# A change to a kernel

A Trainium2 kernel in raw Bass. Each change is traced through the code before it is run; then its result is given, and at the end why.

## The inputs

From the reference program:

~~~python
D_MODEL = 1024
BATCH = 1
SEQ = 512
DEPTH = 1
D_INNER = D_MODEL
M_WIDTH = D_INNER // 2
M_HEADS = 4
M_HEAD_DIM = M_WIDTH // M_HEADS
H_WIDTH = D_INNER - M_WIDTH
H_GROUPS = 8
HYENA_ORDER = 2
N_DIR = 2
CHUNK = 128
FILTER_EMB = 33
FILTER_HIDDEN = 64
N_SIN = 3
DECAY_TARGET = 1e-2
FAST_DECAY_PCT = 0.3
SLOW_DECAY_PCT = 1.5
D_FF = 4 * D_MODEL
N_GATE = 2 * N_DIR * M_HEADS
EPS = 1e-6
OFF_MQ = 0
OFF_MK = OFF_MQ + M_WIDTH
OFF_HV = OFF_MK + M_WIDTH
OFF_HX1 = OFF_HV + H_WIDTH
OFF_HX2 = OFF_HX1 + H_WIDTH
N_CONV = OFF_HX2 + H_WIDTH
OFF_MV = N_CONV
OFF_MO = OFF_MV + M_WIDTH
OFF_GATE = OFF_MO + M_WIDTH
N_IN = OFF_GATE + N_GATE
CHUNK_2 = 64
HEAD_DIM = 64
POOL_WINDOWS = (2, 4, 8, 16)
POOL_WIDTH = D_MODEL // 4
POOL_GROUP = POOL_WIDTH // len(POOL_WINDOWS)
DSA_WIDTH = 3 * D_MODEL // 8
DSA_HEADS = DSA_WIDTH // HEAD_DIM
FOX_WIDTH = 3 * D_MODEL // 8
FOX_HEADS = FOX_WIDTH // HEAD_DIM
MIX_WIDTH = POOL_WIDTH + DSA_WIDTH + FOX_WIDTH
IDX_HEADS = 8
IDX_DIM = 32
def setup_inputs(seed=0):
    out = dict(first_inputs(seed))
    for name, value in second_inputs(seed + 1).items():
        if name != "x":
            out[name + "_2"] = value
    return out
def setup_inputs(seed=0):
    import zlib
    import numpy as np
    out = dict(_drawn_inputs(seed))
    spreads = {}
    factors = {'norm_g_2': 8.0, 'pool_scale_2': 4.036, 'fox_bf_2': 2.813, 'final_g_2': 2.805}
    for name, (base, spread) in spreads.items():
        noise = np.random.default_rng([zlib.crc32(name.encode()), seed]).standard_normal(out[name].shape)
        drawn = base * np.exp(spread * noise) if base else spread * noise
        out[name] = __import__('jax').numpy.asarray(drawn.astype(out[name].dtype))
    for name, factor in factors.items():
        out[name] = (out[name] * factor).astype(out[name].dtype)
    return out
~~~

## The kernel

This version passes the check below. Parts that the changes do not touch are left out, as marked.

~~~python
from contextlib import ExitStack
import numpy as np
import concourse.bass as bass
from concourse import mybir
F32 = mybir.dt.float32
ALU = mybir.AluOpType
ACT = mybir.ActivationFunctionType
AX_X = mybir.AxisListType.X
P = 128
S = 512
NT = S // P
D = 1024
ND = D // P
HALF = D // 2
MH = 4
ND2 = 2 * MH
NCONV = 5 * HALF
NCT = NCONV // P
# ... lines 19 to 36 left out
NEG = -1e30
# ... lines 38 to 41 left out
TWO_PI_LO = 2 * np.pi - 6.28125
PI = float(np.nextafter(np.float32(np.pi), np.float32(0)))
ROW_CONV_W, ROW_CONV_B = 0, 3 * NCT
ROW_MIX_PRE = ROW_CONV_B + NCT
ROW_MLP_PRE = ROW_MIX_PRE + ND
ROW_MLSTM_W = ROW_MLP_PRE + ND
ROW_HYENA_W = ROW_MLSTM_W + MH
ROW_NORM2 = ROW_HYENA_W + MH
ROW_POOL = ROW_NORM2 + ND
# ... lines 51 to 85 left out
CHANNELS = {"out0": [("yT", j) for j in range(ND)],
# ... lines 87 to 90 left out
def psum_order():
# ... lines 92 to 99 left out
    def begin(h):
        return [("s", h)] + [(what, h, d) for d in range(2) for what in ("bc", "up")]
    def end(h):
        return [(what, h, d) + m for d in range(2) for what, m in (("in", ()), ("nd", (0,)), ("nd", (1,)))]
    o = [("cols",)] + norm(0)[:4] + [("fcols",), ("f", 0)] + norm(0)[4:] + [("f", 1), ("gate",), ("f", 2)] + group("hv")
    o += [("ft", q, t, d) for q in range(2) for t in range(NT) for d in range(2)]
    o += [("K", q, c, f, odd) for q in range(2) for c in range(2) for f in range(NF) for odd in range(2)]
# ... lines 107 to 114 stand in the diff
    o += [("ix", i, h) for i in range(1, NT) for h in range(IH)]
    for g in ("fq", "fk", "fg", "fv"):
        o += group(g)
    for n, (kind, h) in enumerate(HEADS):
# ... lines 119 to 132 left out
def bank_table():
    order = psum_order()
    assert len(set(order)) == len(order)
    return {name: (n % 8, n // 8) for n, name in enumerate(order)}
def constants():
    f32 = np.float32
    n = np.concatenate([np.arange(0, S, 2), np.arange(1, S, 2)])
    ang = np.pi * (((2 * np.arange(S // 2)[None, :] + 1) * n[:, None]) % (4 * S)) / (2 * S)
    dft = np.stack([np.cos(ang), np.sin(ang)]).astype(f32)
    bands = (EMB - 1) // 2
    t = np.linspace(0.0, 1.0, S, dtype=f32)[:, None]
    turn = (f32(2.0 * np.pi) * np.arange(S, dtype=f32)[:, None] / f32(S)).astype(f32)
    fr = np.linspace(1e-4, bands - 1, bands, dtype=f32)[None, :]
    z = np.concatenate([t, np.cos(fr * turn), -np.sin(fr * turn)], axis=-1).astype(f32)
    lo, hi = np.log(1e-2) / 1.5, np.log(1e-2) / 0.3
    deltas = np.abs(np.linspace(lo, hi, HALF, dtype=f32))
    window = (np.exp(-t * deltas[None, :]) / S).astype(f32)[n]
# ... lines 150 to 156 stand in the diff
    rows = np.zeros((ND2, S + ND2 + 2), f32)
    rows[:, 0:S] = np.arange(S) % P != 0
    rows[:, S:S + ND2] = np.eye(ND2)
    rows[:MH, -2] = 1
    rows[MH:, -1] = 1
    return {
        "c_dft_in": dft, "c_dft_out": np.ascontiguousarray(dft.transpose(0, 2, 1)),
        "c_z": np.ascontiguousarray(z[n].T), "c_window": window, "c_window_b": window_b,
        "c_masks": masks, "c_inv_count": inv_count, "c_rows": rows,
    }
def build_program(nc, a, out):
    BANK = bank_table()
    with ExitStack() as ctx:
        def sb(name, shape):
            return ctx.enter_context(nc.sbuf_tensor(name, shape, F32))
        def sem(name):
            return ctx.enter_context(nc.semaphore(name))
# ... lines 174 to 181 stand in the diff
        rows_c = sb("rows_c", [ND2, S + ND2 + 2])
        chunk_reset = rows_c[:, 0:S]
        ident8 = rows_c[:, S:S + ND2]
        is_f, is_b = rows_c[:, S + ND2:S + ND2 + 1], rows_c[:, S + ND2 + 1:]
        gbias = sb("gbias", [ND2, 2])
        fbias = sb("fbias", [AH, 1])
        ones8 = sb("ones8", [ND2, P])
        one_col = sb("one_col", [P, 1])
        minus_half = sb("minus_half", [P, NT * HG])
        sumsq = sb("sumsq", [P, 6, 2, NT])
        rstd = sb("rstd", [P, 6, NT])
        sumsq_h, rstd_h = sb("sumsq_h", [P, NT * HG]), sb("rstd_h", [P, NT * HG])
        sumsq_m, rstd_m = sb("sumsq_m", [P, MH, NT]), sb("rstd_m", [P, MH, NT])
        gcol = sb("gcol", [P, 4, NT, ND2])
        decay = sb("decay", [P, ND2, NT])
        m_start = sb("m_start", [ND2, NT + 1])
        dec8 = sb("dec8", [ND2, NT])
        dblk = sb("dblk", [ND2, ND2, NT])
        den = sb("den", [P, 2, NT])
        gate_w = sb("gate_w", [P, ND, 16])
        gate_w2 = sb("gate_w2", [P, ND, GF + ND2])
        iw = sb("iw", [P, NT, IH])
        top8 = sb("top8", [P, 8])
        smax = sb("smax", [P, 3, NT])
        ssum = sb("ssum", [P, 3, NT])
        pool_w = sb("pool_w", [P, 2, P])
        main_kb = 136.25
        main = sb("main", [P, int(main_kb * 256)])
        def at(kb, *shape, parts=P):
            n = int(np.prod(shape))
            o = int(round(kb * 256))
            assert o + n <= main_kb * 256, (kb, shape)
            v = main[0:parts, o:o + n]
            if len(shape) == 2:
                v = v.rearrange("p (a b) -> p a b", b=shape[1])
            if len(shape) == 3:
                v = v.rearrange("p (a b c) -> p a b c", b=shape[1], c=shape[2])
            return v
# ... lines 220 to 240 left out
        qT, kT = at(80, MH, S), at(88, MH, S)
        ktok = at(96, MH, NT, P)
        v1 = at(104, NT, MH * (P + 1)).rearrange("p t (h c) -> p t h c", h=MH)
        o_gate = x[:, 0:2, :].rearrange("p a b -> p (a b)").rearrange("p (t c) -> p t c", t=NT)
        hm = at(0, NT, HALF)
        x_rows = x[0:ND2, 2:4, :].rearrange("p a b -> p (a b)").rearrange("p (t c) -> p t c", c=S)
# ... lines 247 to 253 stand in the diff
        inter = [at(kb + 10.5, NT, P + 1) for kb in (112.25, 32)]
        nd = [at(kb + 12.75, NT, P + 1) for kb in (112.25, 32)]
        sq_h, sq_m = at(16, NT, HALF), at(24, NT, HALF)
# ... lines 257 to 274 left out
        wik = at(128, ND, P)
        inv_count = at(128, 2, S)
        ps = [ctx.enter_context(nc.psum_tensor(f"bank{n}", [P, 512], F32)) for n in range(8)]
        bank_full = [sem(f"bank_full{n}") for n in range(8)]
        bank_free = [sem(f"bank_free{n}") for n in range(8)]
        slot_loaded = [sem(f"slot_loaded{n}") for n in range(NSLOT)]
        mlp_loaded = [sem(f"mlp_loaded{n}") for n in range(2)]
        (ld_cols, ld_masks, ld_fcols, ld_filter, ld_filt_w4, ld_window, ld_dft, ld_rows, ld_gate, ld_fb, ld_mix_post,
         ld_mlp_post, ld_final, ld_pool, ld_count, stored) = (sem("ld_" + n) for n in (
             "cols masks fcols filter filt_w4 window dft rows gate fb mix_post mlp_post final pool count stored").split())
        dve_step, act_step, pool_step = sem("dve_step"), sem("act_step"), sem("pool_step")
        consts_set, v1_ones = sem("consts_set"), sem("v1_ones")
        ld_x = [sem(f"ld_x{t}") for t in range(NT)]
        sumsq_ready = [sem(f"sumsq_ready{s}") for s in range(6)]
        rstd_ready = [sem(f"rstd_ready{s}") for s in range(6)]
        rstd_h_ready, rstd_m_ready = sem("rstd_h_ready"), sem("rstd_m_ready")
        mix_ready, x_ready, xn_ready = sem("mix_ready"), sem("x_ready"), sem("xn_ready")
        sin_arg_ready, hidden_ready, taps_ready = (sem(n) for n in "sin_arg_ready hidden_ready taps_ready".split())
        conv_bias_ready, q_ready, k_silu, k_ready = (sem(n) for n in "conv_bias_ready q_ready k_silu k_ready".split())
        minus_ready, mirror_ready, spec_ready, skip_ready, long_ready = (
# ... lines 295 to 303 stand in the diff
        fgate_abs, fsoft_ready, nf_ready = sem("fgate_abs"), sem("fsoft_ready"), sem("nf_ready")
        smax_ready, prob_ready, og_ready = (sem(n) for n in "smax_ready prob_ready og_ready".split())
        win_ready, pool_w_ready = sem("win_ready"), sem("pool_w_ready")
        out_ready = sem("out_ready")
        def full(eng, name):
            b, k = BANK[name]
            eng.wait_ge(bank_full[b], k + 1)
            return ps[b]
        def free(ins, name):
            return ins.then_inc(bank_free[BANK[name][0]], 1)
        def taken(eng, name):
            b, k = BANK[name]
            eng.wait_ge(bank_free[b], k + 1)
        def stepper(eng, step):
            count = [0]
            def done(ins):
                count[0] += 1
                ins.then_inc(step, 1)
                eng.wait_ge(step, count[0])
# ... lines 323 to 330 left out
        group_at = {g: n for n, g in enumerate(GROUP_ORDER)}
        block = ctx.enter_context(nc.Block())
        @block.sync
        def _(sp):
# ... lines 335 to 345 left out
            sp.dma_start(masks[:, :, :], a["c_masks"].rearrange("m p n -> p m n")).then_inc(ld_masks, 16)
# ... lines 347 to 370 left out
            for kind in range(2):
                for d in range(2):
                    o = (2 * d + kind) * MH
                    sp.dma_start(gbias[d * MH:(d + 1) * MH, kind:kind + 1],
                                 a["b_gates"][o:o + MH].rearrange("(r o) -> r o", o=1)).then_inc(ld_rows, 16)
# ... lines 376 to 385 left out
            sp.wait_ge(gated, MH)
# ... lines 387 to 429 left out
        def _(pe):
            order = psum_order()
            at_tile = [0]
            def tile(name):
                assert order[at_tile[0]] == name, (order[at_tile[0]], name)
                at_tile[0] += 1
                b, k = BANK[name]
                if k:
                    pe.wait_ge(bank_free[b], k)
                return ps[b]
            def made(ins, name):
                ins.then_inc(bank_full[BANK[name][0]], 1)
# ... lines 442 to 521 left out
            for q in range(2):
                for t in range(NT):
                    for d in range(2):
                        j = 2 * d + q
                        made(pe.matmul(tile(("ft", q, t, d))[:, :], hidden[:, t * P:(t + 1) * P],
                                       filt_w4[:, j * HALF:(j + 1) * HALF], start=True, stop=True), ("ft", q, t, d))
            def transform(name, c, f, odd, source):
# ... lines 529 to 532 left out
                made(mm, name)
# ... lines 534 to 540 left out
            def turn_conv(lo):
                for n in range(lo, lo + 4):
                    taken(pe, ("cv", n))
                    o = tile(("cvT", n))
                    for t in range(NT):
                        src = conv[n].rearrange("p (m two) -> p two m", two=2)[:, t // NF, (t % NF) * P:(t % NF + 1) * P]
                        mm = pe.transpose(o[:, t * P:(t + 1) * P], src, ident)
                    made(mm, ("cvT", n))
# ... lines 549 to 563 left out
            def back(q):
                pe.wait_ge(spec_ready, NF * (q + 1))
                for t in range(NT):
# ... lines 567 to 572 left out
                    made(mm, ("y", q, t))
# ... lines 574 to 577 left out
            o = tile(("gcol",))
            for n, row in enumerate((r_i, r_a, r_b, r_lf)):
                for c in range(NT):
                    k = (n * NT + c) * ND2
                    mm = pe.transpose(o[:, k:k + ND2], row[:, c * P:(c + 1) * P], ident8)
            made(mm, ("gcol",))
            pe.wait_ge(dblk_ready, 1)
            made(pe.matmul(tile(("decay",))[:, 0:ND2 * NT], ones8[:, :], dblk[:, :, :].rearrange("k r c -> k (r c)"),
                           start=True, stop=True), ("decay",))
            def turn_keys(h):
                o = tile(("kt", h))
                pe.wait_ge(k_ready, h + 1)
                for c in range(NT):
                    mm = pe.transpose(o[:, c * P:(c + 1) * P], kT[:, h, c * P:(c + 1) * P], ident)
                made(mm, ("kt", h))
            def head_begin(h):
                o = tile(("s", h))
                pe.wait_ge(q_ready, h + 1)
                for c in range(NT):
                    cs = slice(c * P, (c + 1) * P)
                    mm = pe.matmul(o[:, cs], kT[:, h, cs], qT[:, h, cs], start=True, stop=True)
# ... lines 599 to 605 stand in the diff
                        taken(pe, ("mv", t))
                    for c in range(3):
                        n = c if d == 0 else NT - 1 - c
                        mm = pe.matmul(o[:, c * (P + 1):(c + 1) * (P + 1)], kw[h % 2][d][c], v1[:, n, h, :], start=True, stop=True)
                    made(mm, ("up", h, d))
            def head_end(h):
                for d in range(2):
                    o = tile(("in", h, d))
                    taken(pe, ("up", h, d))
                    for c in range(1, NT):
                        n = c if d == 0 else NT - 1 - c
                        mm = pe.matmul(o[:, (c - 1) * (P + 1):c * (P + 1)], qT[:, h, n * P:(n + 1) * P], state[h % 2][d][:, c - 1, :],
                                       start=True, stop=True)
                    made(mm, ("in", h, d))
                    pe.wait_ge(p_ready, 2 * h + d + 1)
                    for m in range(2):
                        o = tile(("nd", h, d, m))
                        for j in range(2):
                            n = 2 * m + j
                            mm = pe.matmul(o[:, j * (P + 1):(j + 1) * (P + 1)], wts[h % 2][d][:, n, :], v1[:, n, h, :],
                                           start=True, stop=True)
                        made(mm, ("nd", h, d, m))
            def turn_out(j):
                if j < MH:
                    pe.wait_ge(yn_m_ready, j + 1)
                else:
                    pe.wait_ge(yn_h_ready, NT)
                source = hm if j < MH else sig[2]
                o = tile(("yT", j))
                for t in range(NT):
                    mm = pe.transpose(o[:, t * P:(t + 1) * P], source[:, t, (j % MH) * P:(j % MH + 1) * P], ident)
                made(mm, ("yT", j))
            turn_keys(0)
            project("mv")
            head_begin(0)
# ... lines 641 to 644 left out
            head_begin(1)
            turn_keys(2)
            head_end(0)
# ... lines 648 to 657 stand in the diff
            begin_early("out0", (4, 5, 6, 7, 0, 1))
            for j in (2, 3):
                turn_out(j)
# ... lines 661 to 667 left out
            with pe.Fori(0, NFF // 8) as i:
                for j in range(8):
# ... lines 670 to 673 left out
                    w = mlp_slot[j // 4].rearrange("p (k n) -> p k n", k=ND)
                    for k in range(ND):
                        mm = pe.matmul(ps[b][:, :], w[:, k, (j % 4) * P:(j % 4 + 1) * P], xT[:, k, :],
                                       start=(k == 0), stop=(k == ND - 1))
                    mm.then_inc(bank_full[b], 1)
            down = [tile(("ff2", n)) for n in range(2 * NT)]
            for g in range(NFF // 4):
# ... lines 681 to 685 left out
                for j, n in tiles:
# ... lines 687 to 690 left out
                    if f == NFF - 1:
                        made(mm, ("ff2", n))
# ... lines 693 to 700 left out
            for i in range(1, NT):
                for h in range(IH):
                    o = tile(("ix", i, h))
                    r = ID * (h % 4)
                    made(pe.matmul(o[:, 0:(i + 1) * P], iqT[r:r + ID, h // 4, i * P:(i + 1) * P],
# ... lines 706 to 708 left out
            def scores(kind, h):
                if kind == "f":
                    pe.wait_ge(nf_ready, 1)
                    made(pe.matmul(tile(("nF", h))[:, :], ident8[0:AH, h:h + 1].broadcast_to([AH, P]), f_n, start=True, stop=True), ("nF", h))
# ... lines 713 to 717 left out
                for i in range(NT):
# ... lines 719 to 721 left out
                    if kind == "f":
                        mm = pe.matmul(o[:, i * P:(i + 1) * P], ident, causal, start=False, stop=True)
                    made(mm, (kind + "s", h, i))
            def values(n, kind, h):
                pr, pt = prob[n % 3], probT[n % 2]
                at0 = 0
                for i in range(NT):
                    o = tile((kind + "T", h, i))
                    pe.wait_ge(prob_ready, NT * n + i + 1)
                    for s in range(i + 1):
                        mm = pe.transpose(o[:, s * P:(s + 1) * P], pr[:, (at0 + s) * P:(at0 + s + 1) * P], ident)
                    made(mm, (kind + "T", h, i))
# ... lines 734 to 773 left out
        def _(ac):
# ... lines 775 to 789 left out
            def normed(s, t):
                _, n, xn = NORMS[s]
                ac.wait_ge(rstd_ready[n], t + 1)
                ac.activation(xn[:, t, :], x[:, t, :], ACT.Copy, scale=rstd[:, n, t:t + 1]).then_inc(xn_ready, 1)
# ... lines 794 to 805 left out
            def conv_bias(n):
# ... lines 807 to 811 left out
                ac.activation(conv[n], full(ac, name)[:, :], ACT.Identity, bias=scol(ROW_CONV_B + n),
                              scale=scol(ROW_CONV_W + NCT + n)).then_inc(conv_bias_ready, 1)
            def take_turned(n):
# ... lines 815 to 817 left out
                free(ac.activation(sig[q][:, :, j * P:(j + 1) * P],
                                   full(ac, name)[:, :].rearrange("p (t c) -> p t c", t=NT), ACT.Copy), name)
# ... lines 820 to 830 left out
            def take_even(o, name):
                free(ac.activation(o, full(ac, name)[:, :], ACT.Copy), name)
# ... lines 833 to 847 left out
            done(ac.activation(r_a, r_a, ACT.Exp, scale=-1.0))
            ac.activation(r_a, r_a, ACT.Ln, bias=one_col[0:ND2, :]).then_inc(softplus_ready, 1)
# ... lines 850 to 854 left out
            ac.activation(r_den, r_den, ACT.Exp, scale=-1.0).then_inc(exps_ready, 1)
            ac.activation(r_in, r_in, ACT.Exp).then_inc(exps_ready, 1)
            ac.activation(r_w, r_w, ACT.Exp).then_inc(exps_ready, 1)
            ac.activation(dec8[:, :], dec8[:, :], ACT.Exp).then_inc(exps_ready, 1)
# ... lines 859 to 869 left out
                else:
                    ac.activation(kT[:, n - 4, :], conv[n], ACT.Silu).then_inc(k_silu, 1)
            def take_keys(h):
# ... lines 873 to 882 stand in the diff
                    o = full(ac, name)
                    if d or h >= 2:
                        for m in range(2):
                            taken(ac, ("nd", h, 0, m) if d else ("nd", h - 2, 1, m))
                    for c in range(1, NT):
                        n = c if d == 0 else NT - 1 - c
                        i = ac.activation(inter[h % 2][:, n, :], o[:, (c - 1) * (P + 1):c * (P + 1)], ACT.Copy,
                                          scale=gcol[:, 2, n, d * MH + h:d * MH + h + 1])
                    free(i, name)
            def take_out(j):
                name = ("yT", j)
                row = ROW_MLSTM_W + j if j < MH else ROW_HYENA_W + j - MH
                o = full(ac, name)[:, :]
                to = xT[:, j, :]
                if j >= MH:
                    o = o.rearrange("p (two m) -> p two m", two=2)
                    to = to.rearrange("p (m two) -> p two m", two=2)
                free(ac.activation(to, o, ACT.Copy, scale=scol(row)), name)
            take_keys(0)
            ac.wait_ge(v1_ones, 1)
            for t in range(NT):
                name = ("mv", t)
                free(ac.activation(v1[:, t, :, 0:P], full(ac, name)[:, :].rearrange("p (h c) -> p h c", h=MH), ACT.Copy), name)
            head_begin(0)
# ... lines 907 to 909 left out
            for t in range(NT):
                name = ("mo", t)
                free(ac.activation(o_gate[:, t, :], full(ac, name)[:, :], ACT.Sigmoid), name)
            head_begin(1)
            take_keys(2)
            head_end(0)
# ... lines 916 to 929 stand in the diff
            renew(1, lambda t: [(1, ("mx01", t))])
            first = [BANK[("ff1", f)] for f in range(8)]
            with ac.Fori(0, NFF // 8) as i:
# ... lines 933 to 938 left out
            for j in range(2):
                name = ("iq", j)
                free(ac.activation(iqT[:, j, :], full(ac, name)[:, :], ACT.Copy), name)
            name = ("ik", 0)
            free(ac.activation(ikT, full(ac, name)[:, :], ACT.Copy), name)
            n = 0
            for i in range(1, NT):
                for h in range(IH):
# ... lines 947 to 950 left out
                    free(ac.activation(rdot[n % 2][:, 0:(i + 1) * P], o[:, 0:(i + 1) * P], ACT.Relu), name)
                    n += 1
            def take(g):
                for name, kind, _, _ in GROUPS[g][3]:
                    o = full(ac, name)
                    what, j = name
                    if what in ("fq", "dq"):
                        i = ac.activation(qkT[what][:, j, :], o[:, :], ACT.Copy, scale=HD ** -0.5)
                    elif what in ("fk", "dk"):
                        i = ac.activation(qkT[what][:, j, :], o[:, :], ACT.Copy)
                    elif what in ("fv", "dv"):
                        i = ac.activation(vtok[what[0]][:, j, :], o[:, 0:AW], ACT.Copy)
                    elif what in ("fg", "dg"):
                        i = ac.activation(gtok[what[0]][:, j, :], o[:, 0:AW], ACT.Silu)
                    elif what == "pv":
                        i = ac.activation(pvT[:, j, :], o[:, :], ACT.Copy)
# ... lines 967 to 970 left out
                    free(i, name)
# ... lines 972 to 975 left out
            done(ac.activation(f_a, f_a, ACT.Exp, scale=-1.0))
            ac.activation(f_a, f_a, ACT.Ln, bias=one_col[0:AH, :]).then_inc(fsoft_ready, 1)
            take("fv")
            def forget_rows(n, h):
# ... lines 980 to 982 left out
                free(ac.activation(nf_bc[n % 2], full(ac, name)[:, :], ACT.Copy), name)
            def exps(n, kind, h):
                ac.wait_ge(smax_ready, n + 1)
                at0 = 0
                for i in range(NT):
                    w = (i + 1) * P
                    p = prob[n % 3][:, at0 * P:at0 * P + w]
                    ac.activation(p, p, ACT.Exp, bias=smax[:, n % 3, i:i + 1], accum_out=ssum[:, n % 3, i:i + 1])\
                      .then_inc(prob_ready, 1)
                    at0 += i + 1
            def take_probs(n, kind, h):
                at0 = 0
                for i in range(NT):
# ... lines 996 to 1000 left out
                    free(ac.activation(probT[n % 2][:, at0:at0 + i + 1, :],
                                       o[:, 0:(i + 1) * P].rearrange("p (s c) -> p s c", s=i + 1), ACT.Copy), name)
                    at0 += i + 1
            for n, (kind, h) in enumerate(HEADS):
# ... lines 1005 to 1021 left out
        def _(ve):
# ... lines 1023 to 1090 left out
            def products(q, f):
                n = NF * q + f
                up, um, sp, sm = wave
                for c, (plus, minus) in enumerate(((up, um), (sp, sm))):
# ... lines 1095 to 1102 left out
                    free(ve.tensor_tensor(plus, plus, o, ALU.add), odd)
# ... lines 1104 to 1108 left out
                done(ve.tensor_tensor(wave_tmp[0], up, k1, ALU.mult))
                ve.tensor_tensor(k1, sp, k1, ALU.mult)
                done(ve.tensor_tensor(up, up, k0, ALU.mult))
                ve.tensor_tensor(k0, sp, k0, ALU.mult)
                done(ve.tensor_tensor(k1, k1, up, ALU.add))
# ... lines 1114 to 1120 left out
            def long_conv(q, t):
# ... lines 1122 to 1127 left out
                free(ve.tensor_tensor(z, full(ve, name)[:, :], z, ALU.add), name)
                taken(ve, name)
                ve.tensor_tensor(g, z, g, ALU.mult).then_inc(long_ready, 1)
            def unflip(o, i):
                done(ve.tensor_scalar(o, i, is_f, None, ALU.mult))
                return ve.scalar_tensor_tensor(out=o, in0=i[:, ::-1], scalar=is_b, in1=o, op0=ALU.mult, op1=ALU.add)
# ... lines 1134 to 1138 left out
            done(unflip(r_lf, r_f))
# ... lines 1140 to 1144 left out
            done(ve.tensor_tensor_scan(r_b, chunk_reset, r_lf, 0.0, ALU.mult, ALU.add))
            done(ve.tensor_tensor(r_e, r_e, r_b, ALU.subtract))
            done(ve.memset(m_start[:, :], 0.0))
            for c in range(NT):
# ... lines 1149 to 1151 left out
                done(ve.tensor_tensor(m_start[:, c + 1:c + 2], r_m[:, last], r_b[:, last], ALU.add))
            m_last = chunks(r_m)[:, :, P - 1:P]
            ve.tensor_tensor(r_den, r_m, r_b, ALU.add)
            ve.tensor_tensor(chunks(r_in), m_start[:, 0:NT].rearrange("k (c o) -> k c o", o=1).broadcast_to([ND2, NT, P]),
                             chunks(r_m), ALU.subtract)
            ve.tensor_tensor(chunks(r_w), chunks(r_e), m_last.broadcast_to([ND2, NT, P]), ALU.subtract)
# ... lines 1158 to 1164 left out
            done(unflip(r_f, r_m))
# ... lines 1166 to 1168 left out
            ve.tensor_tensor(dblk[:, :, :], dec8[:, :].rearrange("k (o c) -> k o c", o=1).broadcast_to([ND2, ND2, NT]),
                             ident8.rearrange("k (r o) -> k r o", o=1).broadcast_to([ND2, ND2, NT]), ALU.mult)\
# ... lines 1171 to 1177 left out
            name = ("gcol",)
            free(ve.tensor_copy(gcol[:, :, :, :].rearrange("p a c r -> p (a c r)"),
                                full(ve, name)[:, 0:4 * NT * ND2]), name)
            name = ("decay",)
            free(ve.tensor_copy(decay[:, :, :].rearrange("p r c -> p (r c)"), full(ve, name)[:, 0:ND2 * NT]), name)
# ... lines 1183 to 1222 stand in the diff
                    taken(ve, ("in", h, d))
                    for m in range(2):
                        name = ("nd", h, d, m)
                        o = full(ve, name)
                        for j in range(2):
                            n = 2 * m + j
                            src = o[:, j * (P + 1):(j + 1) * (P + 1)]
                            if n == first_n:
                                i = ve.tensor_copy(nd_h[:, n, :], src)
                            else:
                                i = ve.tensor_tensor(nd_h[:, n, :], src, inter_h[:, n, :], ALU.add)
                        free(i, name)
                    taken(ve, ("nd", h, d, 0))
                    taken(ve, ("nd", h, d, 1))
                    dn = nd_h[:, :, P:P + 1]
                    q = den[:, 0, :].rearrange("p (c o) -> p c o", o=1)
                    done(ve.scalar_tensor_tensor(out=q, in0=dn, scalar=-1.0, in1=dn, op0=ALU.mult, op1=ALU.max))
                    done(ve.tensor_tensor(q, q, gcol[:, 1, :, r:r + 1], ALU.max))
                    done(ve.reciprocal(den[:, 1, :], den[:, 0, :]))
                    rec = den[:, 1, :].rearrange("p (c o) -> p c o", o=1).broadcast_to([P, NT, P])
                    hs = hm[:, :, h * P:(h + 1) * P]
                    if d == 0:
                        done(ve.tensor_tensor(hs, nd_h[:, :, 0:P], rec, ALU.mult))
# ... lines 1246 to 1263 stand in the diff
                ve.tensor_tensor(y, y, r.broadcast_to([P, NT, P]), ALU.mult).then_inc(yn_m_ready, 1)
            head_begin(0)
            for f in range(NF):
                products(1, f)
            for t in range(NT):
# ... lines 1269 to 1278 stand in the diff
            head_end(3)
            mlstm_norm(2)
            mlstm_norm(3)
            def scale_rows(s, sources, loaded):
                ve.wait_ge(loaded, 16)
                for t in range(NT):
                    ve.wait_ge(rstd_ready[s], t + 1)
                    for half, (source, name) in enumerate(sources(t)):
# ... lines 1287 to 1289 left out
                        if name:
                            free(i, name)
                        else:
                            i.then_inc(mix_ready, 1)
            for t in range(NT):
                name = ("mx00", t)
                free(ve.tensor_copy(mixed[:, t, 0:512], full(ve, name)[:, :]), name)
# ... lines 1297 to 1303 left out
            for t in range(NT):
                name = ("iw", t)
                free(ve.tensor_scalar(iw[:, t, :], full(ve, name)[:, 0:IH], IH ** -0.5, None, ALU.mult), name)
# ... lines 1307 to 1309 left out
            for i in range(1, NT):
                w = (i + 1) * P
                sc = score[:, i - 1, 0:w]
                for h in range(IH):
# ... lines 1314 to 1318 left out
                    else:
                        ins = ve.scalar_tensor_tensor(out=sc, in0=r, scalar=iw[:, i, h:h + 1], in1=sc, op0=ALU.mult, op1=ALU.add)
# ... lines 1321 to 1323 left out
            for i in range(1, NT):
# ... lines 1325 to 1331 left out
                ve.tensor_scalar(sc, sc, NEG, None, ALU.mult).then_inc(sel_ready, 1)
            name = ("ff", 0)
            free(ve.tensor_scalar(f_f, full(ve, name)[0:AH, :], fbias[:, :], None, ALU.add), name)
# ... lines 1335 to 1339 left out
            ve.tensor_tensor_scan(f_n, one_col[0:AH, :].broadcast_to([AH, S]), f_f, 0.0, ALU.mult, ALU.add).then_inc(nf_ready, 1)
            def maxima(n, kind, h):
# ... lines 1342 to 1349 left out
                for i in range(NT):
                    w = (i + 1) * P
                    name = (kind + "s", h, i)
                    if kind == "f":
                        bias = nf_bc[n % 2][:, 0:w]
                    else:
                        bias = chunk_bias if i == 0 else score[:, i - 1, 0:w]
# ... lines 1357 to 1383 left out
            for half in range(2):
                for t in range(NT):
                    name = (f"fx{half}", t)
                    xs = x[:, t, half * 512:(half + 1) * 512]
                    free(ve.tensor_tensor(xs, xs, full(ve, name)[:, :], ALU.add), name)
# ... lines 1389 to 1394 left out
        def _(po):
            done = stepper(po, pool_step)
            def root(o, i, n, ready):
                done(po.tensor_scalar(o, i, 1.0 / n, EPS, ALU.mult, ALU.add))
                po.tensor_tensor(o, o, minus_half[:, 0:o.shape[1]], ALU.pow).then_inc(ready, 1)
            def norm_root(s, t, count):
                po.wait_ge(sumsq_ready[s], count)
                r = rstd[:, s, t:t + 1]
                done(po.tensor_scalar(r, sumsq[:, s, 0, t:t + 1], sumsq[:, s, 1, t:t + 1], EPS, ALU.add, ALU.add))
                po.tensor_tensor(r, r, minus_half[:, 0:1], ALU.pow).then_inc(rstd_ready[s], 1)
            def add_rows(s, count, scaled):
                for t in range(NT + 1):
                    if t < NT:
                        norm_root(2 * s - 1, t, count(t))
                        po.wait_ge(ld_x[t], 32)
                        for half in range(2):
                            cols = slice(half * 512, (half + 1) * 512)
                            scaled(t, half)
                            po.tensor_tensor(x[:, t, cols], x[:, t, cols], mixed[:, t, cols], ALU.add).then_inc(x_ready, 1)
# ... lines 1414 to 1421 left out
            po.memset(gate_w2[:, :, ND2:GF], 0.0).then_inc(gate_w_ready, 1)
            po.wait_ge(ld_gate, 16)
            for kind in range(2):
                src = gate_w[:, :, :].rearrange("p k (d j c) -> p k d j c", d=2, j=2)[:, :, :, kind, :]
                dst = gate_w2[:, :, GF * kind:GF * kind + ND2].rearrange("p k (d c) -> p k d c", d=2)
                po.tensor_copy(dst, src).then_inc(gate_w_ready, 1)
            n = 0
            for q in range(2):
                for t in range(NT):
# ... lines 1431 to 1434 left out
                    po.tensor_tensor(f, f, b, ALU.add).then_inc(taps_ready, 1)
                    n += 1
            po.memset(v1[:, :, :, P:P + 1], 1.0).then_inc(v1_ones, 1)
            def mirror(q, f):
                n = NF * q + f
                _, um, _, sm = wave
# ... lines 1441 to 1445 left out
                po.tensor_tensor(k1, sm, k1, ALU.mult)
                done(po.tensor_tensor(um, um, k0, ALU.mult))
                po.tensor_tensor(k0, sm, k0, ALU.mult)
                done(po.tensor_tensor(k1, k1, um, ALU.add))
# ... lines 1450 to 1456 left out
            def state_keys(h):
                taken(po, ("kt", h))
                taken(po, ("gcol",))
                for d in range(2):
                    if h >= 2:
                        full(po, ("up", h - 2, d))
                    for c in range(3):
                        n = c if d == 0 else NT - 1 - c
                        i = po.tensor_scalar(kw[h % 2][d][c], ktok[:, h, n, :], gcol[:, 3, n, d * MH + h:d * MH + h + 1],
# ... lines 1466 to 1481 stand in the diff
            for h in range(MH):
                po.wait_ge(k_silu, h + 1)
                po.tensor_scalar(kT[:, h, :], kT[:, h, :], P ** -0.5, None, ALU.mult).then_inc(k_ready, 1)
# ... lines 1485 to 1489 left out
            po.wait_ge(long_ready, 2 * NT)
            for t in range(NT):
                po.tensor_tensor(sq_h[:, t, :], sig[2][:, t, :], sig[2][:, t, :], ALU.mult).then_inc(sq_h_ready, 1)
# ... lines 1493 to 1502 stand in the diff
            first = [BANK[("ff1", f)] for f in range(8)]
            for n in range(4):
                po.engine_nop().then_inc(act_ready, 1)
            with po.Fori(0, NFF // 8) as i:
                for j in range(8):
# ... lines 1508 to 1510 left out
                    ins = po.tensor_tensor(act[:, bass.ds(8 * i + j, 1), :], r, r, ALU.mult)
                    ins.then_inc(act_ready, 1)
            add_rows(2, lambda t: 2 * t + 2, lambda t, half: taken(po, ("ff2", 2 * t + half)))
            for half in range(2):
# ... lines 1515 to 1517 left out
                po.tensor_copy(wik[:, 4 * half:4 * half + 4, :].rearrange("p k (r c) -> p k r c", r=4),
                               src.broadcast_to([P, 4, 4, ID])).then_inc(wik_ready, 1)
# ... lines 1520 to 1526 left out
            def add_back(o, i, by):
                done(po.tensor_copy(o[:, 0:by], i[:, 0:by]))
                done(po.tensor_tensor(o[:, by:S], i[:, by:S], i[:, 0:S - by], ALU.add))
# ... lines 1530 to 1545 left out
def kernel(**inputs):
# ... lines 1547 to 1550 left out
    for name, value in {**inputs, **constants()}.items():
        arr = np.ascontiguousarray(value)
# ... lines 1553 to 1557 left out
    return np.asarray(result.results[0]["out"])
~~~

## The check

Each version is built for the chip and then run in the instruction-level simulator with its race detector on. The run must end, and the outputs must be finite and agree with the reference within bounds. A version can fail by a data race, a semaphore race, a deadlock, NaN or inf, wrong values, a read of memory that it has not written, or a refusal by the build. The simulator fills memory that was never written with NaN and refuses most reads of bytes that still belong to an earlier tile.

## Change 1, to the kernel above

~~~diff
--- before.py
+++ after.py
@@ -107,8 +107,8 @@
     o += group("hx1") + turned(8, 12) + group("hx2") + turned(12, 16) + group("mq") + turned(16, 20)
     o += spectrum(0) + group("mk") + [("y", 0, t) for t in range(NT)] + [("gcol",), ("decay",), ("kt", 0)] + group("mv")
     o += begin(0) + spectrum(1) + [("kt", 1)] + group("mo") + [("y", 1, t) for t in range(NT)]
-    o += begin(1) + [("kt", 2)] + end(0) + begin(2) + [("kt", 3)] + end(1) + [("yT", j) for j in range(MH, ND)]
-    o += begin(3) + end(2) + [("yT", 0)] + end(3) + [("yT", 1)]
+    o += begin(1) + [("kt", 2)] + end(0) + begin(2) + [("kt", 3)] + end(1)
+    o += begin(3) + end(2) + [("yT", j) for j in range(MH, ND)] + [("yT", 0)] + end(3) + [("yT", 1)]
     o += group("out0") + [("yT", 2), ("yT", 3)] + group("out1") + norm(1)
     o += [("ff1", f) for f in range(NFF)] + [("ff2", n) for n in range(2 * NT)]
     o += norm(2) + group("index")
@@ -150,7 +150,7 @@
     window_b = window[:P].copy()
     window_b[0] = 0
     i, j = np.arange(P)[:, None], np.arange(P)[None, :]
-    masks = np.stack([np.eye(P), i <= j, i >= j, np.where(j <= i, 0.0, NEG),
+    masks = np.stack([np.eye(P), np.where(i <= j, 0.0, NEG), np.where(i >= j, 0.0, NEG),
                       np.where((i < HD) & (j >= HD), NEG, 0.0)]).astype(f32)
     count = np.minimum(np.arange(S) + 1, np.array([2, 4, 8, 16])[:, None])
     inv_count = (1.0 / np.repeat(count, HD, axis=0)).astype(f32)
@@ -174,8 +174,8 @@
         slots = sb("weight_slots", [P, NSLOT, 4, 512])
         x = sb("x", [P, NT, D])
         xT = sb("xT", [P, ND, S])
-        masks = sb("masks", [P, 5, P])
-        ident, keep_f, keep_b, causal, chunk_bias = (masks[:, n, :] for n in range(5))
+        masks = sb("masks", [P, 4, P])
+        ident, cut_after, causal, chunk_bias = (masks[:, n, :] for n in range(4))
         colv = sb("colv", [P, N_ROWS])
         fcol = sb("fcol", [FHID, 6])
         row_bc = sb("row_bc", [P, D])
@@ -247,7 +247,6 @@
         r_e, r_lf = (at(72 + 2 * n, S, parts=ND2) for n in range(2))
         r_den, r_in, r_w, r_m = (at(128.25 + 2 * n, S, parts=ND2) for n in range(4))
         r_a, r_b, r_i, r_f = (x_rows[:, n, :] for n in range(4))
-        s_mask = [[at(48 + 4 * n + 2 * d, NT, P) for d in range(2)] for n in range(2)]
         wts = [[at(kb + 2 * d, NT, P) for d in range(2)] for kb in (112.25, 32)]
         kw = [[[at(kb + 1.5 * d + 0.5 * c, P) for c in range(3)] for d in range(2)] for kb in (116.25, 8)]
         state = [[at(kb + 7 + 1.75 * d, 3, P + 1) for d in range(2)] for kb in (112.25, 32)]
@@ -295,9 +294,9 @@
             sem(n) for n in "minus_ready mirror_ready spec_ready skip_ready long_ready".split())
         gate_w_ready, gate_abs, softplus_ready, exp_args, exps_ready, rows_ready, dblk_ready = (
             sem(n) for n in "gate_w_ready gate_abs softplus_ready exp_args exps_ready rows_ready dblk_ready".split())
-        kw_ready, wts_ready, p_ready, h_ready = (sem(n) for n in "kw_ready wts_ready p_ready h_ready".split())
+        kw_ready, first_state, p_ready, h_ready = (sem(n) for n in "kw_ready first_state p_ready h_ready".split())
         sq_h_ready, gsum_h_ready, yn_h_ready = (sem(n) for n in "sq_h_ready gsum_h_ready yn_h_ready".split())
-        gated, sq_m_ready, gsum_m_ready, yn_m_ready = (sem(n) for n in "gated sq_m_ready gsum_m_ready yn_m_ready".split())
+        gated, sumsq_m_ready, yn_m_ready = sem("gated"), sem("sumsq_m_ready"), sem("yn_m_ready")
         relu_ready, act_ready, act_used = sem("relu_ready"), sem("act_ready"), sem("act_used")
         wik_ready, rdot_used = sem("wik_ready"), sem("rdot_used")
         sel_ready = sem("sel_ready")
@@ -599,7 +598,10 @@
                 made(mm, ("s", h))
                 for d in range(2):
                     r = d * MH + h
-                    made(pe.matmul(tile(("bc", h, d))[:, :], ident8[:, r:r + 1].broadcast_to([ND2, P]), r_f, start=True, stop=True), ("bc", h, d))
+                    o = tile(("bc", h, d))
+                    pe.matmul(o[:, :], ident8[:, r:r + 1].broadcast_to([ND2, P]), r_f, start=True, stop=False)
+                    cut = (cut_after, causal)[d].rearrange("p (o l) -> p o l", o=1).broadcast_to([P, NT, P])
+                    made(pe.matmul(o[:, :], ident, cut, start=False, stop=True), ("bc", h, d))
                     o = tile(("up", h, d))
                     pe.wait_ge(kw_ready, 2 * h + d + 1)
                     for t in range(NT):
@@ -648,10 +650,10 @@
             head_begin(2)
             turn_keys(3)
             head_end(1)
+            head_begin(3)
+            head_end(2)
             for j in range(MH, ND):
                 turn_out(j)
-            head_begin(3)
-            head_end(2)
             turn_out(0)
             head_end(3)
             turn_out(1)
@@ -873,10 +875,25 @@
                 name = ("kt", h)
                 free(ac.activation(ktok[:, h, :, :], full(ac, name)[:, :].rearrange("p (c d) -> p c d", c=NT), ACT.Copy), name)
             def head_begin(h):
+                taken(ac, ("gcol",))
                 for d in range(2):
-                    taken(ac, ("bc", h, d))
-                    w = wts[h % 2][d]
-                    ac.activation(w, w, ACT.Exp).then_inc(wts_ready, 1)
+                    r = d * MH + h
+                    name = ("bc", h, d)
+                    o = full(ac, name)
+                    if h >= 2:
+                        full(ac, ("nd", h - 2, d, 1))
+                    for c in range(NT):
+                        i = ac.activation(wts[h % 2][d][:, c, :], o[:, c * P:(c + 1) * P], ACT.Exp, bias=gcol[:, 0, c, r:r + 1])
+                    free(i, name)
+                    o = full(ac, ("up", h, d))
+                    if h >= 2:
+                        full(ac, ("in", h - 2, d))
+                    ac.activation(state[h % 2][d][:, 0, :], o[:, 0:P + 1], ACT.Copy).then_inc(first_state, 1)
+            def square_head(h):
+                ac.wait_ge(gated, h + 1)
+                for t in range(NT):
+                    ac.activation(sq_m[:, t, h * P:(h + 1) * P], hm[:, t, h * P:(h + 1) * P], ACT.Square, scale=P ** -0.5,
+                                  accum_out=sumsq_m[:, h, t:t + 1]).then_inc(sumsq_m_ready, 1)
             def head_end(h):
                 for d in range(2):
                     name = ("in", h, d)
@@ -916,14 +933,19 @@
             head_begin(2)
             take_keys(3)
             head_end(1)
+            square_head(0)
+            head_begin(3)
+            head_end(2)
+            square_head(1)
             for j in range(MH, ND):
                 take_out(j)
-            head_begin(3)
-            head_end(2)
             take_out(0)
             head_end(3)
-            for j in range(1, MH):
-                take_out(j)
+            square_head(2)
+            take_out(1)
+            square_head(3)
+            take_out(2)
+            take_out(3)
             for t in range(NT):
                 taken(ac, ("mx00", t))
                 square(1, 0, t, mixed[:, t, 0:512])
@@ -1183,40 +1205,25 @@
             taken(ve, ("gcol",))
             taken(ve, name)
             def head_begin(h):
-                name = ("s", h)
-                o = full(ve, name)[:, :].rearrange("p (c l) -> p c l", c=NT)
-                sm = s_mask[h % 2]
-                for d, keep in enumerate((keep_f, keep_b)):
-                    i = ve.tensor_tensor(sm[d], o, keep.rearrange("p (o l) -> p o l", o=1).broadcast_to([P, NT, P]), ALU.mult)
-                free(i, name)
+                o = full(ve, ("s", h))[:, :].rearrange("p (c l) -> p c l", c=NT)
                 for d in range(2):
                     r = d * MH + h
-                    name = ("bc", h, d)
-                    o = full(ve, name)
+                    taken(ve, ("bc", h, d))
                     w = wts[h % 2][d]
-                    if h >= 2:
-                        full(ve, ("nd", h - 2, d, 1))
-                    for c in range(NT):
-                        i = ve.tensor_scalar(w[:, c, :], o[:, c * P:(c + 1) * P], gcol[:, 0, c, r:r + 1], 0.0,
-                                             ALU.add, ALU.min)
-                    free(i, name)
+                    i = ve.tensor_tensor(w, o, w, ALU.mult).then_inc(p_ready, 1)
+                    if d == 1:
+                        ve.wait_ge(p_ready, 2 * h + 2)
+                        free(ve.engine_nop(), ("s", h))
                     name = ("up", h, d)
-                    o = full(ve, name)
+                    o_up = full(ve, name)
                     st = state[h % 2][d]
-                    if h >= 2:
-                        full(ve, ("in", h - 2, d))
-                    done(ve.tensor_copy(st[:, 0, :], o[:, 0:P + 1]))
+                    ve.wait_ge(first_state, 2 * h + d + 1)
                     done(ve.scalar_tensor_tensor(out=st[:, 1, :], in0=st[:, 0, :], scalar=decay[:, r, 1:2],
-                                                 in1=o[:, P + 1:2 * (P + 1)], op0=ALU.mult, op1=ALU.add))
+                                                 in1=o_up[:, P + 1:2 * (P + 1)], op0=ALU.mult, op1=ALU.add))
                     free(ve.scalar_tensor_tensor(out=st[:, 2, :], in0=st[:, 1, :], scalar=decay[:, r, 2:3],
-                                                 in1=o[:, 2 * (P + 1):3 * (P + 1)], op0=ALU.mult, op1=ALU.add), name)
+                                                 in1=o_up[:, 2 * (P + 1):3 * (P + 1)], op0=ALU.mult, op1=ALU.add), name)
             def head_end(h):
                 nd_h, inter_h = nd[h % 2], inter[h % 2]
-                taken(ve, ("s", h))
-                for d in range(2):
-                    w = wts[h % 2][d]
-                    ve.wait_ge(wts_ready, 2 * h + d + 1)
-                    ve.tensor_tensor(w, w, s_mask[h % 2][d], ALU.mult).then_inc(p_ready, 1)
                 for d in range(2):
                     r = d * MH + h
                     first_n = 0 if d == 0 else NT - 1
@@ -1246,33 +1253,32 @@
                     else:
                         done(ve.tensor_tensor(nd_h[:, :, 0:P], nd_h[:, :, 0:P], rec, ALU.mult))
                         ve.tensor_tensor(hs, hs, nd_h[:, :, 0:P], ALU.add).then_inc(h_ready, 1)
-            def hyena_norm():
+            def hyena_sums():
                 ve.wait_ge(sq_h_ready, NT)
                 ve.tensor_reduce(sumsq_h[:, :], sq_h.rearrange("p t (g c) -> p (t g) c", g=HG), AX_X, ALU.add)\
                   .then_inc(gsum_h_ready, 1)
+            def hyena_norm():
                 ve.wait_ge(rstd_h_ready, 1)
                 for t in range(NT):
                     y = sig[2][:, t, :].rearrange("p (g c) -> p g c", g=HG)
                     r = rstd_h[:, t * HG:(t + 1) * HG].rearrange("p (g o) -> p g o", o=1)
                     ve.tensor_tensor(y, y, r.broadcast_to([P, HG, HALF // HG]), ALU.mult).then_inc(yn_h_ready, 1)
             def mlstm_norm(h):
-                ve.wait_ge(sq_m_ready, h + 1)
-                ve.tensor_reduce(sumsq_m[:, h, :], sq_m[:, :, h * P:(h + 1) * P], AX_X, ALU.add).then_inc(gsum_m_ready, 1)
                 ve.wait_ge(rstd_m_ready, h + 1)
                 y = hm[:, :, h * P:(h + 1) * P]
                 r = rstd_m[:, h, :].rearrange("p (t o) -> p t o", o=1)
                 ve.tensor_tensor(y, y, r.broadcast_to([P, NT, P]), ALU.mult).then_inc(yn_m_ready, 1)
-            head_begin(0)
             for f in range(NF):
                 products(1, f)
             for t in range(NT):
                 long_conv(1, t)
             head_begin(1)
             head_end(0)
+            hyena_sums()
             head_begin(2)
-            hyena_norm()
             head_end(1)
             head_begin(3)
+            hyena_norm()
             mlstm_norm(0)
             head_end(2)
             mlstm_norm(1)
@@ -1466,16 +1472,14 @@
                                              None, ALU.mult)
                     i.then_inc(kw_ready, 1)
             def gate_head(h):
-                y, sq = hm[:, :, h * P:(h + 1) * P], sq_m[:, :, h * P:(h + 1) * P]
+                y = hm[:, :, h * P:(h + 1) * P]
                 po.wait_ge(h_ready, h + 1)
                 for t in range(NT):
                     taken(po, ("mo", t))
                 po.tensor_tensor(y, y, o_gate[:, :, h * P:(h + 1) * P], ALU.mult).then_inc(gated, 1)
-                po.wait_ge(gated, h + 1)
-                po.tensor_tensor(sq, y, y, ALU.mult).then_inc(sq_m_ready, 1)
             def head_root(h):
-                po.wait_ge(gsum_m_ready, h + 1)
-                root(rstd_m[:, h, :], sumsq_m[:, h, :], P, rstd_m_ready)
+                po.wait_ge(sumsq_m_ready, NT * (h + 1))
+                root(rstd_m[:, h, :], sumsq_m[:, h, :], 1, rstd_m_ready)
             for f in range(NF):
                 mirror(0, f)
             skip(0)
@@ -1493,10 +1497,8 @@
             state_keys(2)
             po.wait_ge(gsum_h_ready, 1)
             root(rstd_h[:, :], sumsq_h[:, :], HALF // HG, rstd_h_ready)
-            gate_head(0)
             state_keys(3)
-            head_root(0)
-            for h in range(1, MH):
+            for h in range(MH):
                 gate_head(h)
                 head_root(h)
             add_rows(1, lambda t: NT + t + 1, lambda t, half: taken(po, ("mx01", t)) if half else po.wait_ge(mix_ready, t + 1))
~~~

### Trace

1. The hunks, in order.
   - `psum_order`: the four Hyena `yT` tiles move from after `end(1)` to after `end(2)`.
   - `constants`: the stack becomes eye, a 0/NEG matrix for `i <= j`, a 0/NEG matrix for `i >= j`, and the chunk matrix.
   - SBUF: `masks` becomes `[P, 4, P]`, and `s_mask` is removed.
   - Semaphores: `wts_ready`, `sq_m_ready` and `gsum_m_ready` go; `first_state` and `sumsq_m_ready` come.
   - PE: `bc` becomes two accumulating matmuls, and the calls follow the new order.
   - ScalarE: exponentials straight from `bc`, the first state copy, and `square_head`.
   - VectorE: `head_begin` is rewritten, the mask multiply leaves `head_end`, `hyena_sums` is split off, `mlstm_norm` shrinks, and the call list changes.
   - Pool: `gate_head` loses its square, `head_root` waits on `sumsq_m_ready` with n = 1, and the calls are reordered.

2. Do the masks fit their consumers? The unchanged line after the stack still supplies `np.where((i < HD) & (j >= HD), NEG, 0.0)`, giving matrices 0..3 for four names. The old `causal` used `j <= i`, the same predicate as `i >= j`. Direction 0 kept `i <= j`, which is `cut_after`; direction 1 kept `i >= j`, which is `causal`. The names match the data.

3. Is the `bc` accumulation sound? `start=True, stop=False` writes all 512 columns of 128 partitions, then `start=False` adds `ident.T @ cut` on the same 512 columns. The bits set by the first are set for the second, as the Trainium skill's PSUM page describes. The bank belongs to one tile, so no other group opens in it. The moving operand has 4 × 128 = 512 columns, one bank. Kept entries gain 0, cut entries about -1e30, and Exp then gives 0. The old `min` with 0 has gone; the cut removes the noncausal entries. The definition of `r_f` is partly left out, so the kept exponents are not settled by printed lines.

4. Can ScalarE overwrite `wts` or `state` too early? For h = 2 it waits for `full(("nd", 0, d, 1))` before `wts[0][d]`, and `full(("in", 0, d))` before `state[0][d][:, 0, :]`. Those are the last PE readers of each slot, and their completions raise the banks. VectorE writes states 1 and 2 only after `first_state` reaches 2h + d + 1, so it also follows those reads. The `up` bank is read by ScalarE first, then by VectorE after that wait, so no bank conflict arises.

5. Does the score bank get released after both reads? In VectorE `head_begin(h)`, d = 0 and d = 1 each do `ve.tensor_tensor(w, o, w, ALU.mult).then_inc(p_ready, 1)`. At d = 1 comes `ve.wait_ge(p_ready, 2 * h + 2)` and a nop that increments `("s", h)`. With h = 0 the threshold is 2, with h = 1 it is 4, with h = 3 it is 8. This is sound only if head h's call is preceded by the calls for every lower head.

6. Is that precondition met? The VectorE main list before the change was `head_begin(0)`, `products(1, f)`, `long_conv(1, t)`, `head_begin(1)`, `head_end(0)`. The diff has `-            head_begin(0)` just above `for f in range(NF):`, and none of its added lines in the VectorE body is `head_begin(0)`. The hunk header says 33 lines become 32: removals are 1 (`def hyena_norm`), 2 (in `mlstm_norm`), 1 (`head_begin(0)`), 1 (`hyena_norm()`), five in all; additions are four. The count agrees with a true deletion. From the definition of `head_begin` to this list no original line is left out, so no other call for head 0 hides before `head_begin(1)`.

7. What still expects head 0 on VectorE? PE runs `head_begin(0)` and fills `("s", 0)`, two `bc` and two `up` tiles. ScalarE `head_begin(0)` frees the two `bc` banks, but only VectorE frees `("s", 0)` and `("up", 0, d)`. With eight banks and `BANK = (n % 8, n // 8)`, the tile eight places after `("s", 0)` needs its release: `pe.wait_ge(bank_free[b], k)`. `begin(0)` holds five tiles, followed by `spectrum(1)`, `("kt", 1)`, the `mo` group and four `y` tiles. The eighth place therefore comes before `begin(1)`. The size of `spectrum(1)` is left out, but either way PE stops before or inside these groups.

8. Could something else raise that semaphore? The count is cumulative per bank, and the only VectorE instruction that frees `("s", h)` is in `head_begin(h)`. Later tiles of that bank cannot be made or freed until PE passes the wait. VectorE goes to `products(1, 0)` and then `long_conv(1, t)`, which ends in `full(ve, name)` for `("y", 1, t)`, then `head_begin(1)`, which needs `("s", 1)`. PE cannot reach that tile. VectorE waits on PE, and PE waits on a release nobody issues.

9. Suppose banks were set aside: is there a second block? In `head_begin(1)` the two multiplies bring `p_ready` to 2, and VectorE then waits for 2 * 1 + 2 = 4. VectorE is the only engine that increments it and is itself stopped, so this wait also never ends. Both blocks are certain on every schedule.

10. Remaining places. `square_head(h)` waits `gated >= h + 1`, issues four Squares with scale `P ** -0.5`, and each raises `sumsq_m_ready`; Pool waits NT(h + 1), and n = 1 matches a mean already formed. PE and ScalarE both turn j = 4..7, 0, then 1, matching `psum_order`. `hyena_sums` before `head_begin(2)` feeds Pool's `gsum_h_ready` wait, and `hyena_norm` follows it. In `mlstm_norm` the removed reduction has its replacement on ScalarE. None adds a fault of its own.

11. Weighing: the deleted VectorE call for head 0 leaves three banks unreleased and `p_ready` two short. No data need be wrong before the engines stall; the stale state of head 0 would only be read past that point. The forecast is a deadlock.

Verdict before the run: it deadlocks (chance of passing: 3 in 100).

### Result

The version deadlocked.

~~~text
DeadlockException: Deadlock detected!
simulate(): machine quiescent with 40 timeline(s) still parked — deadlock:
  Core 0: DVE waits for PE, PE waits for ACT, ACT waits for DVE.
  The program has branches, so an instruction said to be still to come may never run.
  Core 0: DVE is stuck at I-4404 (EventSemaphore, just before kernel.py:1123): bank_full1 (Sem101) is 13 and must be >= 14. PE I-817 (Matmult, kernel.py:530) would add 1, b
~~~

## Trying a fix

Steps 6 to 8 found it: VectorE never calls `head_begin(0)`, so `("s", 0)` stays unreleased. The cut message fits: `bank_full1` at 13 needs 14, likely for the `spectrum(1)` tile eight places later. Restoring the call before `products(1, f)` supplies every release and step 9's two `p_ready` increments.

~~~diff
--- before.py
+++ after.py
@@ -1269,4 +1269,5 @@
                 r = rstd_m[:, h, :].rearrange("p (t o) -> p t o", o=1)
                 ve.tensor_tensor(y, y, r.broadcast_to([P, NT, P]), ALU.mult).then_inc(yn_m_ready, 1)
+            head_begin(0)
             for f in range(NF):
                 products(1, f)
~~~

PE and ScalarE finish their head 0 work without needing the new VectorE call, so it can run before `products(1, f)` and close no cycle. Its two multiplies make the nop's threshold of 2 reachable, and the later thresholds follow. The risk is a fault hidden until now: ScalarE now writes `wts` and `state` itself, and which earlier buffers share those bytes rests on left-out lines. The rewritten head sequence otherwise traces cleanly. Chance of passing: 87 in 100.

The patched version passed the check.

The run confirms that the restored call ends the deadlock and exposes no second fault in the simulator; the patched version was not run on a chip. It cures the fault and gives up nothing of the new head code. "PE and ScalarE finish their head 0 work" is false beyond `head_begin(0)`: PE's `head_end(0)` needs VectorE's `("up", 0, d)` releases and `p_ready`. The `spectrum(1)` tile was a guess at left-out lines. The cut message says that PE waits for ACT and ACT for DVE, and it does not name `("s", 0)`; that link rests on the deleted call in the diff and on the patch, which restores that one call.

## Why change 1 failed

The rule comes from the code: a wait needs an increment that is issued, and `pe.wait_ge(bank_free[b], k)` is a cumulative count that no later tile of the bank can make up. Before the change VectorE called `head_begin(0)` ahead of `products(1, f)`, and that call released the head's `s`, `bc` and `up` tiles. The change moved the `bc` releases to ScalarE but left the `s` and `up` releases in the VectorE helper, whose call for head 0 it deleted. A chip executing these semaphores would hang too, by the code; not run.

The trace in hindsight. The forecast was right. Step 6 decided it, and its hunk count (five removals, four additions) holds. Step 8 is false in "VectorE goes to `products(1, 0)` and then `long_conv(1, t)`, which ends in `full(ve, name)`": the message stops VectorE earlier, in `products`: line 1123 of the changed file is line 1101 of the kernel above, because the hunks before it add 22 lines. Step 9 is false in "Both blocks are certain on every schedule": the `p_ready` wait of 4, reached with 2, comes in `head_begin(1)`, which VectorE does not reach. The patched version keeps that wait, and with the head 0 call its count is met. Step 7 holds whatever the size of the left-out `spectrum(1)`, since the tiles of `begin(0)`, `("kt", 1)`, the `mo` group and the four `y` tiles already cover more than eight places. Step 3's doubt about the kept exponents is settled only in the simulator, by the patched version.

To carry over. When a change reorders or rewrites per-head helpers that exist on several engines, list each engine's calls for every head and check that each tile PE fills still has its release and that each other counted wait still gets its increments.
